# A change to a kernel

A Trainium2 kernel in Tile. Each change is traced through the code before it is run; then its result is given, and at the end why.

## The inputs

From the reference program:

~~~python
D_MODEL = 1024
BATCH = 1
SEQ = 256
DEPTH = 1
ROPE_THETA = 10000.0
NORM_EPS = 1e-6
GN_EPS = 1e-5
RET_HEADS = 4
RET_DK = 64
RET_DV = 128
RET_CHUNK = 128
NSA_HEADS = 8
NSA_KV_HEADS = 2
NSA_DK = 64
NSA_GROUP = NSA_HEADS // NSA_KV_HEADS
CMP_BLOCK = 32
CMP_STRIDE = 16
CMP_HID = 256
SLC_BLOCK = 64
SLC_TOPK = 16
SLC_LOCAL = 2
WINDOW = 512
NSA_QBLOCK = 128
SEL_BIG = 1e9
NEG = -1e30
D_RET = RET_HEADS * RET_DV
D_NSA = NSA_HEADS * NSA_DK
D_MIX = D_RET + D_NSA
RET_QK = RET_HEADS * RET_DK
NSA_KV = NSA_KV_HEADS * NSA_DK
NSA_GATES = 3 * NSA_HEADS
SPLITS = [RET_QK, RET_QK, D_RET, D_RET, D_NSA] + [NSA_KV] * 6 + [NSA_GATES]
IN_COLS = sum(SPLITS)
D_FF = 2816
CONV_WIDTH = 3
HGRN_HEADS = 8
HGRN_DK = 128
HGRN_DV = D_MODEL // HGRN_HEADS
HGRN_KEY_WIDTH = HGRN_HEADS * HGRN_DK
HGRN_WIDTH = HGRN_HEADS * HGRN_DV
HGRN_CHUNK = 64
HYENA_WIDTH = D_MODEL
HYENA_SHORT = 3
HYENA_BANDS = 16
HYENA_EMB = 1 + 2 * HYENA_BANDS
HYENA_FILTER_HIDDEN = 64
PEER_HEADS = 8
def setup_inputs(seed=0):
    out = dict(first_inputs(seed))
    for name, value in second_inputs(seed + 1).items():
        if name != "x":
            out[name + "_2"] = value
    return out
def setup_inputs(seed=0):
    import zlib
    import numpy as np
    out = dict(_drawn_inputs(seed))
    spreads = {}
    factors = {'ret_gn_w': 3.49,
     'cmp_k_pos': 46.385,
     'cmp_v_pos': 5.25,
     'norm_mix_post': 3.033,
     'norm_ffn_pre': 3.095,
     'norm_ffn_post': 4.147,
     'norm_mix_g_2': 7.52,
     'hgrn_lb_logits_2': 8.0,
     'hgrn_norm_g_2': 41.799,
     'hyena_conv_b_2': 31.188,
     'filt_w1_2': 3.268,
     'filt_b1_2': 8.0,
     'filt_freq1_2': 8.0,
     'filt_w2_2': 3.158,
     'filt_b2_2': 8.0,
     'filt_freq2_2': 8.0,
     'filt_w3_2': 2.987,
     'filt_decay_2': 8.0,
     'norm_ffn_g_2': 50.008,
     'norm_final_g_2': 22.667}
    for name, (base, spread) in spreads.items():
        noise = np.random.default_rng([zlib.crc32(name.encode()), seed]).standard_normal(out[name].shape)
        drawn = base * np.exp(spread * noise) if base else spread * noise
        out[name] = __import__('jax').numpy.asarray(drawn.astype(out[name].dtype))
    for name, factor in factors.items():
        out[name] = (out[name] * factor).astype(out[name].dtype)
    return out
~~~

## The kernel

This version passes the check below. Parts that the changes do not touch are left out, as marked.

~~~python
import math
from contextlib import ExitStack
import numpy as np
import concourse.bass as bass
import concourse.tile as tile
from concourse import mybir
from concourse._compat import with_exitstack
import concourse._compat as _compat
def _warn_once_fixed(msg, *args, **kwargs):
    kwargs.pop("level", None)
    pass
_compat.warn_once_per_call_stack = _warn_once_fixed
_compat.log.warn_once_per_call_stack = _warn_once_fixed
try:
    import concourse.bass as _b
    _b.log.warn_once_per_call_stack = _warn_once_fixed
except Exception:
    pass
F32 = mybir.dt.float32
F32R = mybir.dt.float32r
BF = mybir.dt.bfloat16
I32 = mybir.dt.int32
U32 = mybir.dt.uint32
AF = mybir.ActivationFunctionType
OP = mybir.AluOpType
AX = mybir.AxisListType
PS = bass.MemoryType.PSUM
T = 256
D = 1024
NEG = -1e30
def _consts():
# ... lines 32 to 40 left out
    def rope(pos):
        ang = (pos.astype(f)[None, :] * inv[(p % 32)][:, None]).astype(f)
        return np.cos(ang).astype(f), (np.sin(ang) * sign[:, None]).astype(f)
# ... lines 44 to 50 left out
    dec = np.where(diff[:, None, :] >= 0,
                   np.exp(lg[None, :, None].astype(np.float64) * np.maximum(diff, 0)[:, None, :]), 0.0)
    c["decay"] = (dec * 0.125).astype(f).reshape(128, 1024)
    t = np.arange(T).reshape(2, 128).T
    valid = (np.arange(16)[None, None, :] * 16 + 31 <= t[:, :, None]) & (np.arange(16) < 15)
# ... lines 56 to 105 left out
    def pack_a(w, cols):
        wc = w[:, np.concatenate(cols)].reshape(8, 128, len(cols), 128)
        return np.ascontiguousarray(wc.transpose(2, 1, 0, 3)).reshape(len(cols), 128, 1024)
    def pack_b(w):
        k, n = w.shape
        wc = w.reshape(k // 256, 2, 128, n // 512, 512)
        return np.ascontiguousarray(wc.transpose(3, 0, 2, 1, 4)).reshape(n // 512, k // 256, 128, 1024)
# ... lines 113 to 172 left out
def tile_block(ctx: ExitStack, tc: tile.TileContext, a, out):
    nc = tc.nc
    E = ctx.enter_context
    cons = E(tc.tile_pool(name="cons", bufs=1))
    wp = E(tc.tile_pool(name="wp", bufs=1))
    hpool = E(tc.tile_pool(name="hT", bufs=1))
    xst = ExitStack()
    act = xst.enter_context(tc.tile_pool(name="act", bufs=1))
    psum = E(tc.tile_pool(name="psum", bufs=1, space=PS))
    NRAW, NHI = 4, 3
    def pmm(shape, dt=F32):
        return psum.tile(shape, dt, name="mm", bufs=4)
    def pax(shape, dt=F32):
        return psum.tile(shape, dt, name="ax", bufs=4)
    ident = cons.tile([128, 128], F32, name="ident")
    mhalf = cons.tile([128, 8], F32, name="mhalf")
    nc.vector.memset(mhalf, -0.5)
    def f32(ap):
        return ap.bitcast(F32)
    sides = []
    def pump(n):
        while n > 0 and sides:
            try:
                next(sides[0])
                n -= 1
            except StopIteration:
                sides.pop(0)
    def beside(gen):
        sides.append(gen)
        return gen
    def finish(gen):
        while gen in sides:
            pump(1)
    def flush():
        pump(1 << 30)
    def zipped(*gens):
        gens = list(gens)
        while gens:
            for g in list(gens):
                try:
                    yield next(g)
                except StopIteration:
                    gens.remove(g)
    cnt = [0]
    def chunk(src, n=1024, pool_lo=0.0, gate=None):
        r = wp.tile([128, n], F32, name="wraw", bufs=NRAW)
        nc.sync.dma_start(r, src)
        hi = wp.tile([128, n], F32R, name="whi", bufs=NHI)
        if gate is not None:
            nc.vector.tensor_copy(hi[:, 0:1], gate[0][:, 0:1])
        nc.scalar.activation(hi, r, AF.Copy)
        lo = wp.tile([128, n], F32R, name="wlo", bufs=3)
        if gate is not None:
            nc.vector.tensor_copy(lo[:, 0:1], gate[1][:, 0:1])
        cnt[0] += 1
        eng = nc.gpsimd if (cnt[0] * pool_lo) % 1.0 + pool_lo >= 1.0 else nc.vector
        eng.tensor_tensor(lo, r, f32(hi), OP.subtract)
        return hi, lo
    def split(hi, lo, src):
        nc.scalar.activation(hi, src, AF.Copy)
        nc.vector.tensor_tensor(lo, src, f32(hi), OP.subtract)
    def lin_a(ps, w, xs, pool=None):
        (wh, wl), (xh, xl) = w, xs
        for k in range(8):
            s = slice(k * 128, k * 128 + 128)
            nc.tensor.matmul(ps, wh[:, s], xh[:, k, :], start=(k == 0), stop=False)
            nc.tensor.matmul(ps, wh[:, s], xl[:, k, :], start=False, stop=False)
        for k in range(8):
            s = slice(k * 128, k * 128 + 128)
            nc.tensor.matmul(ps, wl[:, s], xh[:, k, :], start=False, stop=(k == 7))
    def lin_b(ps2, w, xs, k0, nk, first, last, n=512, tiles=(0, 1)):
        (wh, wl), (xh, xl) = w, xs
        for i in tiles:
            ti = slice(i * 128, i * 128 + 128)
            for q, (wt, xt) in enumerate(((wh, xh), (wh, xl), (wl, xh))):
                for k in range(nk):
                    nc.tensor.matmul(ps2[i], xt[:, k0 + k, ti], wt[:, k * n:(k + 1) * n],
                                     start=(first and q == 0 and k == 0),
                                     stop=(last and q == 2 and k == nk - 1))
    def bcast_row(name):
        src = a[name]
        t = act.tile([128, D], F32, name="nw", bufs=2)
        nc.sync.dma_start(t, bass.AP(tensor=src.tensor, offset=src.offset, ap=[[0, 128], [1, D]]))
        return t
    def rstd_of(ss, n, scale, eps):
        nc.vector.tensor_scalar(ss, ss, scale, eps, op0=OP.mult, op1=OP.add)
        r = cons.tile([128, n], F32, name="rstd", bufs=4)
        nc.gpsimd.tensor_tensor(r, ss, mhalf[:, :n], OP.pow)
        return r
    junk = act.tile([128, D], BF, name="junk")
    def rstd_sum(ss):
        nc.vector.tensor_tensor(ss[:, 0:1], ss[:, 0:1], ss[:, 1:2], OP.add)
        return rstd_of(ss[:, 0:1], 1, 1.0 / D, 1e-6)
    def square_sum(ss, h, src):
        nc.scalar.activation(junk[:, :512], src, AF.Square, accum_out=ss[:, h:h + 1])
    def half(h):
        return slice(h * 512, h * 512 + 512)
    class Norm:
        def __init__(self, x, nw):
            self.x, self.nw = x, nw
            self.hi = hpool.tile([128, 8, T], F32R, name="hThi", bufs=1)
            self.lo = hpool.tile([128, 8, T], F32R, name="hTlo", bufs=1)
            self.ss, self.xw, self.dg = {}, {}, {}
        def square(self, i, h):
            if i not in self.ss:
                self.ss[i] = cons.tile([128, 2], F32, name="ss", bufs=4)
            square_sum(self.ss[i], h, self.x[:, i, half(h)])
        def weigh(self, i):
            self.xw[i] = act.tile([128, D], F32, name="xn", bufs=2)
            for h in range(2):
                nc.vector.tensor_tensor(self.xw[i][:, half(h)], self.x[:, i, half(h)], self.nw[:, half(h)], OP.mult)
        def ready(self, i):
            r = rstd_sum(self.ss[i])
            self.dg[i] = act.tile([128, 128], F32, name="diag", bufs=2)
            nc.vector.tensor_scalar(self.dg[i], ident, r, None, op0=OP.mult)
        def turn(self, i):
            ti = slice(i * 128, i * 128 + 128)
            for h in range(2):
                p = pax([128, 4, 128])
                for k in range(4):
                    kk = h * 4 + k
                    nc.tensor.matmul(p[:, k, :], self.xw[i][:, kk * 128:kk * 128 + 128], self.dg[i],
                                     start=True, stop=True)
                split(self.hi[:, h * 4:h * 4 + 4, ti], self.lo[:, h * 4:h * 4 + 4, ti], p)
    class Post:
        def __init__(self, x, nw, norm):
            self.x, self.nw, self.norm = x, nw, norm
            self.ss, self.y = {}, {}
        def piece(self, i, h, ps):
            if i not in self.ss:
                self.ss[i] = cons.tile([128, 2], F32, name="ssp", bufs=2)
                self.y[i] = act.tile([128, D], F32, name="xn", bufs=2)
            square_sum(self.ss[i], h, ps)
            nc.vector.tensor_tensor(self.y[i][:, half(h)], ps, self.nw[:, half(h)], OP.mult)
        def finish(self, i):
            r = rstd_sum(self.ss[i])
            for h in range(2):
                xh = self.x[:, i, half(h)]
                nc.vector.scalar_tensor_tensor(xh, self.y[i][:, half(h)], r, xh, op0=OP.mult, op1=OP.add)
                self.norm.square(i, h)
            self.norm.weigh(i)
            self.norm.ready(i)
    drm = E(tc.tile_pool(name="dram", bufs=1, space=bass.MemoryType.DRAM))
    kfd = drm.tile([8, 128, 512], F32, name="kfd")
    abs_, dftws = [], []
    def filters(fp):
        dftw = fp.tile([128, 2, 2, 128], F32, name="dftw")
        nc.sync.dma_start(dftw, a["dft"][:, 0:512].rearrange("p (c i f) -> p c i f", c=2, i=2))
        dftws.append(dftw)
        tcol = fp.tile([128, 4], F32, name="ftcol")
        nc.sync.dma_start(tcol, a["tcol"])
        fvec = fp.tile([64, 4], F32, name="fvec")
        nc.sync.dma_start(fvec, a["fvec"])
        fw1 = fp.tile([33, 64], F32, name="fw1")
        nc.sync.dma_start(fw1, a["fw1"])
        fw2 = fp.tile([64, 64], F32, name="fw2")
        nc.sync.dma_start(fw2, a["fw2"])
        zT = fp.tile([33, T], F32, name="zT")
        nc.sync.dma_start(zT, a["zT"])
        hid = zT
        for l, wt in enumerate((fw1, fw2)):
            p = pax([128, T])
            nc.tensor.matmul(p[:64], wt, hid, start=True, stop=True)
            y = fp.tile([64, T], F32, name="siny")
            nc.vector.tensor_scalar(y, p[:64], fvec[:, 2 * l:2 * l + 1], fvec[:, 2 * l + 1:2 * l + 2],
                                    op0=OP.add, op1=OP.mult)
            n = fp.tile([64, T], F32, name="sinn", bufs=1)
# ... lines 340 to 347 left out
            hid = fp.tile([64, T], F32, name=f"fhid{l}")
# ... lines 349 to 351 left out
        for j in range(8):
            w3 = fp.tile([64, 2, 128], F32, name="fw3", bufs=2)
            nc.sync.dma_start(w3, a["fw3"][j].rearrange("p (d c) -> p d c", d=2))
            dec = fp.tile([128, 2, 128], F32, name="fdec", bufs=2)
# ... lines 356 to 360 left out
            win = fp.tile([128, 2, 2, 128], F32, name="fwin", bufs=1)
# ... lines 362 to 367 left out
            ab = fp.tile([128, 2, 2, 128], F32, name="fab", bufs=4)
            nc.gpsimd.tensor_tensor(ab[:, 0], win[:, :, 1], win[:, :, 0], OP.add)
            nc.gpsimd.tensor_tensor(ab[:, 1], win[:, :, 1], win[:, :, 0], OP.subtract)
            abs_.append(ab)
            yield
    def spectra(fp):
        for j in range(8):
# ... lines 375 to 379 left out
            od = fp.tile([128, 2, 2, 128], F32, name="fod", bufs=2)
            nc.scalar.activation(od, pk, AF.Copy)
            kf = fp.tile([128, 2, 2, 128], F32, name="fkf", bufs=1)
            nc.gpsimd.tensor_tensor(kf[:, 0], od[:, 0], od[:, 1], OP.add)
            nc.gpsimd.tensor_tensor(kf[:, 1], od[:, 0], od[:, 1], OP.subtract)
            nc.sync.dma_start(kfd[j], kf.rearrange("p a b c -> p (a b c)"))
            yield
    warm = act.tile([128, 512], BF, name="nw", bufs=2)
    nc.gpsimd.memset(warm, 0.0)
    wps = pax([128, 512])
    for _ in range(16):
        nc.tensor.matmul(wps, warm[:, :128], warm, start=True, stop=True)
    x = act.tile([128, 2, D], F32, name="x", bufs=1)
# ... lines 393 to 410 left out
    fpool = fst.enter_context(tc.tile_pool(name="filt", bufs=1))
    filt, specs = filters(fpool), spectra(fpool)
    def way_out(src, nk, xT, post, ahead, aside):
        for hf in range(2):
            pp = [pmm([128, 512]) for _ in range(2)]
            n = nk - hf * NHI
            for c in range(n):
                w = ahead.pop(0) if ahead else chunk(src[hf, c])
                lin_b(pp, w, xT, c * 2, 2, c == 0, c == nk - 1)
                aside(hf, c)
            if hf == 0:
                for i in range(2):
                    post.piece(i, 0, pp[i])
        flush()
        ws = [(c, chunk(src[1, c])) for c in range(n, nk)]
        for i in range(2):
# ... lines 427 to 430 left out
    def turned(nrm):
        next(specs)
        nrm.turn(0)
        for _ in range(3):
            next(specs)
        nrm.turn(1)
        return nrm.hi, nrm.lo
    b1 = ExitStack()
    pool = b1.enter_context(tc.tile_pool(name="b1", bufs=1))
    rope = pool.tile([128, 672], F32, name="rope")
    perm, cosT, sinT = rope[:, 0:128], rope[:, 128:384], rope[:, 384:640]
    ccos, csin = rope[:, 640:656], rope[:, 656:672]
    decay = pool.tile([128, 4, T], F32, name="decay")
    nsac = pool.tile([128, 232], F32, name="nsac")
# ... lines 445 to 447 left out
    cmask = pool.tile([128, 128], BF, name="cmask")
    identb = pool.tile([128, 128], BF, name="identb")
    gnw = pool.tile([128, 4], F32, name="gnw")
    qk = pool.tile([128, 10, T], F32, name="qk")
    silT = pool.tile([128, 4, T], F32, name="silT")
    vb = pool.tile([128, 2, 768], F32, name="vb")
    gate = pool.tile([128, 2, 24], F32, name="gate")
    mixT = (pool.tile([128, 8, T], F32R, name="mixhi"), pool.tile([128, 8, T], F32R, name="mixlo"))
    kc = pool.tile([128, 2, 128], F32, name="kc")
    nc.gpsimd.memset(kc, 0.0)
    vch = pool.tile([128, 8, 64], F32, name="vch")
    flat = {}
    for s in "kv":
        pos = pool.tile([128, 2, 16], F32, name=f"pos{s}")
        fl = pool.tile([128, 16, 2, 16], F32, name=f"flat{s}")
        nc.gpsimd.memset(fl, 0.0)
        flat[s] = (fl, pos)
    def tables():
        nc.sync.dma_start(rope, a["rope"])
        yield
        nc.sync.dma_start(decay, a["decay"].rearrange("p (h t) -> p h t", h=4))
        nc.sync.dma_start(nsac, a["nsa"])
        nc.sync.dma_start(gnw, a["gnw"])
        for s in "kv":
            nc.sync.dma_start(flat[s][1], a[f"c{s}pos"].rearrange("p (b j) -> p b j", b=2))
        nc.vector.tensor_copy(identb, ident)
        nc.vector.tensor_copy(cmask, nsac[:, 0:128])
        yield
    def rope_to(dst, src_ps, n, cos, sin):
        q = pool.tile([128, T], F32, name="qraw", bufs=2)
        nc.scalar.activation(q[:, :n], src_ps, AF.Copy)
        late.append((rope_rest, (dst, q, n, cos, sin)))
    def catch_up():
        while late:
            f, args = late.pop(0)
            f(*args)
    late = []
    def rope_rest(dst, q, n, cos, sin):
        p2 = pax([128, T])
        nc.tensor.matmul(p2[:, :n], perm, q[:, :n], start=True, stop=True)
        t1 = pool.tile([128, T], F32, name="rt1", bufs=2)
        nc.gpsimd.tensor_tensor(t1[:, :n], q[:, :n], cos, OP.mult)
        t2 = pool.tile([128, T], F32, name="rt2", bufs=2)
        nc.vector.tensor_tensor(t2[:, :n], p2[:, :n], sin, OP.mult)
        nc.vector.tensor_tensor(dst, t1[:, :n], t2[:, :n], OP.add)
    def proj_v():
        pv = [[pmm([128, 512]) for _ in range(2)] for _ in range(2)]
        for k in range(8):
            wh, wl = pre[k] if k < 2 else chunk(a["wb1"][k], 792)
            for i in range(2):
                ti = slice(i * 128, i * 128 + 128)
# ... lines 499 to 502 left out
            if k > 2:
                pump(1)
        for i in range(2):
            nc.scalar.activation(gate[:, i, :], pv[i][1][:, 256:280], AF.Sigmoid)
            nc.vector.tensor_copy(vb[:, i, 0:512], pv[i][0])
            nc.vector.tensor_copy(vb[:, i, 512:768], pv[i][1][:, 0:256])
    def proj(j, bank=pmm):
        w = chunk(a["wa1"][j])
        ps = bank([128, T])
        lin_a(ps, w, hT)
        catch_up()
        if j < 10:
            rope_to(qk[:, j, :], ps, T, cosT, sinT)
        elif j < 12:
            fl, pos = flat["kv"[j - 10]]
            v = ps.rearrange("p (n a b) -> p a n b", a=8, b=2)
            for g in range(2):
                gs_ = slice(g * 64, g * 64 + 64)
                for par in range(2):
                    for half in range(2):
                        hs = slice(half * 8, half * 8 + 8)
                        nc.vector.tensor_tensor(
                            fl[par * 64:par * 64 + 64, hs, g, 0:15], v[gs_, :, half:half + 15, par],
                            pos[gs_, par, hs].unsqueeze(2).to_broadcast([64, 8, 15]), OP.add)
        else:
            h = j - 12
            nc.scalar.activation(decay[:, h, :], ps, AF.Copy)
            nc.vector.tensor_scalar(silT[:, h, :], ps, gnw[:, h:h + 1], None, op0=OP.mult)
    def compress():
        hidT, w2 = {}, {}
        for s in "kv":
            fl, pos = flat[s]
            ph = pax([128, 256])
            for c in range(4):
                w1 = wp.tile([128, 4, 256], F32, name="wraw", bufs=NRAW)
# ... lines 538 to 542 left out
            part = pool.tile([128, 256], F32, name="hidp")
# ... lines 544 to 546 left out
            for c in range(2):
                nc.tensor.matmul(pt[:, c, :], part[:, c * 128:c * 128 + 128], stack, start=True, stop=True)
            hidT[s] = pool.tile([128, 2, 2, 16], F32, name=f"hidT{s}")
            nc.scalar.activation(hidT[s].rearrange("p c g n -> p c (g n)"), pt, AF.Gelu_apprx_tanh)
            w2[s] = pool.tile([128, 2, 64], F32, name=f"w2{s}")
            nc.sync.dma_start(w2[s], a[f"c{s}w2"].rearrange("p (c d) -> p c d", c=2))
            yield
        pk = pax([128, 32])
        for dup in range(2):
            for c in range(2):
                nc.tensor.matmul(pk[dup * 64:dup * 64 + 64], w2["k"][:, c, :],
                                 hidT["k"][:, c].rearrange("p g n -> p (g n)"), start=(c == 0), stop=(c == 1))
        ct = pool.tile([128, 2, 16], F32, name="ct")
        st = pool.tile([128, 2, 16], F32, name="st")
        nc.gpsimd.tensor_copy(ct, ccos.unsqueeze(1).to_broadcast([128, 2, 16]))
        nc.gpsimd.tensor_copy(st, csin.unsqueeze(1).to_broadcast([128, 2, 16]))
        fl2 = lambda t: t.rearrange("p g n -> p (g n)")
        rope_to(kc[:, :, 0:16], pk.rearrange("p (g n) -> p g n", g=2), 32, ct, st)
        yield
        catch_up()
        pvc = pax([128, 64])
        hv4 = pool.tile([128, 2, 2, 4, 16], F32, name="hv4")
        for c in range(2):
            nc.vector.tensor_copy(hv4[:, c], hidT["v"][:, c].unsqueeze(2).to_broadcast([128, 2, 4, 16]))
            nc.tensor.matmul(pvc, hv4[:, c].rearrange("p g r n -> p (g r n)"), w2["v"][:, c, :],
                             start=(c == 0), stop=(c == 1))
        nc.vector.tensor_tensor(vch, pvc.unsqueeze(1).to_broadcast([128, 8, 64]),
                                hmask.unsqueeze(2).to_broadcast([128, 8, 64]), OP.mult)
        yield
    ret = []
    ROWS = (slice(0, 64), slice(64, 128))
    def retain():
        s0 = pool.tile([128, 4, T], F32, name="rs0")
        s1 = pool.tile([128, 4, 128], F32, name="t2k", bufs=2)
        for dst, t0, n in ((s0, 0, T), (s1, 128, 128)):
            p = [pax([128, 2, n]) for _ in range(2)]
            for pr in range(2):
                for hh, q in enumerate(ROWS):
                    nc.tensor.matmul(p[hh][:, pr, :], qk[q, 2 + pr, t0:t0 + 128], qk[q, pr, t0:t0 + n],
                                     start=True, stop=True)
            for hh in range(2):
                nc.vector.tensor_tensor(dst[:, hh::2, :], p[hh], decay[:, hh::2, 0:n], OP.mult)
            yield
        for i in range(2):
            po = pax([128, 4, 128])
            for h in range(4):
                nc.tensor.matmul(po[:, h, :], s0[:, h, i * 128:i * 128 + 128], vb[:, 0, h * 128:h * 128 + 128],
                                 start=True, stop=(i == 0))
                if i:
                    nc.tensor.matmul(po[:, h, :], s1[:, h, :], vb[:, 1, h * 128:h * 128 + 128],
                                     start=False, stop=True)
            mu = pool.tile([128, 4], F32, name="mu", bufs=2)
            nc.vector.tensor_reduce(mu, po, AX.X, OP.add)
            nc.vector.tensor_scalar(mu, mu, 1.0 / 128, None, op0=OP.mult)
            cen = pool.tile([128, 4, 128], F32, name="cen", bufs=2)
            nc.vector.tensor_tensor(cen, po, mu.unsqueeze(2).to_broadcast([128, 4, 128]), OP.subtract)
            sq = pool.tile([128, 4, 128], F32, name="t2k", bufs=2)
            nc.scalar.activation(sq, cen, AF.Square)
            va = pool.tile([128, 4], F32, name="va", bufs=2)
            nc.vector.tensor_reduce(va, sq, AX.X, OP.add)
            r = rstd_of(va, 4, 1.0 / 128, 1e-5)
            nc.vector.tensor_tensor(cen, cen, r.unsqueeze(2).to_broadcast([128, 4, 128]), OP.mult)
            ret.append(cen)
            yield
    def retain_out():
        for _ in range(4):
            yield
        for i in range(2):
            pt = pax([128, 4, 128])
            for h in range(4):
                nc.tensor.transpose(pt[:, h, :], ret[i][:, h, :], ident)
            ti = slice(i * 128, i * 128 + 128)
            y = pool.tile([128, 4, 128], F32, name="t2k", bufs=2)
            nc.vector.tensor_tensor(y, pt, silT[:, :, ti], OP.mult)
            split(mixT[0][:, 0:4, ti], mixT[1][:, 0:4, ti], y)
            yield
    ecs, pcTs, pOs, sms, PTs = {}, {}, {}, {}, {}
    def attend_cmp(i, bank=pax):
        ti = slice(i * 128, i * 128 + 128)
        ec = pool.tile([128, 8, 16], F32, name="ec", bufs=2)
        pc = [bank([128, 4, 128]) for _ in range(2)]
        for b in range(4):
            for g, q in enumerate(ROWS):
                nc.tensor.matmul(pc[g][:, b, :], qk[q, 4 + b, ti], kc[q, g, :], start=True, stop=True)
        for g in range(2):
            nc.vector.tensor_tensor(ec[:, g * 4:g * 4 + 4], pc[g][:, :, 0:16],
                                    nvalid[:, i].unsqueeze(1).to_broadcast([128, 4, 16]), OP.add)
        yield
        cm = pool.tile([128, 8], F32, name="cm", bufs=2)
        nc.vector.tensor_reduce(cm, ec, AX.X, OP.max)
        nc.vector.tensor_tensor(ec, ec, cm.unsqueeze(2).to_broadcast([128, 8, 16]), OP.subtract)
        nc.scalar.activation(ec, ec, AF.Exp, scale=0.125)
        nc.vector.tensor_tensor(ec, ec, valid[:, i].unsqueeze(1).to_broadcast([128, 8, 16]), OP.mult)
        nc.vector.tensor_reduce(cm, ec, AX.X, OP.add)
        nc.vector.tensor_scalar(cm, cm, 1e-30, None, op0=OP.max)
        nc.vector.reciprocal(cm, cm)
        nc.vector.tensor_tensor(cm, cm, gate[:, i, 0:8], OP.mult)
        nc.vector.tensor_tensor(ec, ec, cm.unsqueeze(2).to_broadcast([128, 8, 16]), OP.mult)
        ecs[i] = ec
        yield
    def turn_cmp(i):
        ec = ecs[i]
        pct = pax([128, 128])
        nc.tensor.transpose(pct, ec.rearrange("p h n -> p (h n)"), ident)
        pcTs[i] = pool.tile([128, 128], F32, name="pcT", bufs=2)
        nc.vector.tensor_copy(pcTs[i], pct)
        yield
    def scores(i, bp):
        ti = slice(i * 128, i * 128 + 128)
        n = (i + 1) * 128
        if bp == 0:
            sms[i] = [pool.tile([128, 2, 4, 2], F32, name=nm_, bufs=2) for nm_ in ("sm", "nm", "mx")]
        sm, nm, mx = sms[i]
        PT = pool.tile([128, 2, 2, 2, T], F32, name="P", bufs=2)
        PTs[i, bp] = PT
        bs = slice(bp * 2, bp * 2 + 2)
        for bb in range(2):
            b = bp * 2 + bb
            ps = [pax([128, 2, T]) for _ in range(2)]
            for g, q in enumerate(ROWS):
                nc.tensor.matmul(ps[g][:, :, :n], qk[q, 4 + b, ti], qk[q, 8:10, 0:n], start=True, stop=False)
            for p in ps:
                nc.tensor.matmul(p[:, :, n - 128:n], identb, cmask.unsqueeze(1).to_broadcast([128, 2, 128]),
                                 start=False, stop=True)
            for g, p in enumerate(ps):
                nc.vector.tensor_reduce(mx[:, g, b, :], p[:, :, :n], AX.X, OP.max)
                nc.vector.tensor_scalar(nm[:, g, b, :], mx[:, g, b, :], -0.125, None, op0=OP.mult)
                for j in range(2):
                    nc.scalar.activation(PT[:, g, bb, j, :n], p[:, j, :n], AF.Exp, bias=nm[:, g, b, j:j + 1],
                                         scale=0.125, accum_out=sm[:, g, b, j:j + 1])
                yield
        nc.vector.tensor_scalar(sm[:, :, bs], sm[:, :, bs], 1e-30, None, op0=OP.max)
        nc.vector.reciprocal(sm[:, :, bs], sm[:, :, bs])
        for g in range(2):
            nc.vector.tensor_tensor(
                sm[:, g, bs], sm[:, g, bs],
                gate[:, i, 8:24].rearrange("p (j h) -> p h j", j=2)[:, g * 4 + bp * 2:g * 4 + bp * 2 + 2], OP.mult)
        for g in range(2):
            for bb in range(2):
                (nc.gpsimd if bb else nc.vector).tensor_tensor(
                    PT[:, g, bb, :, :n], PT[:, g, bb, :, :n],
                    sm[:, g, bp * 2 + bb, :].unsqueeze(2).to_broadcast([128, 2, n]), OP.mult)
        yield
    def values(i, bp, bank=pmm):
        ti = slice(i * 128, i * 128 + 128)
        PT = PTs[i, bp]
        if bp == 0:
            pOs[i] = pmm([128, 4, 128])
        pO = pOs[i]
        bs = slice(bp * 2, bp * 2 + 2)
        units = [(j, s) for j in range(2) for s in range(i + 1)]
        prev = None
        for u in range(len(units) + 1):
            cur = None
            if u < len(units):
                j, s = units[u]
                p = bank([128, 2, 2, 128])
                for g in range(2):
                    for bb in range(2):
                        nc.tensor.transpose(p[:, g, bb, :], PT[:, g, bb, j, s * 128:s * 128 + 128], ident)
                tt = pool.tile([128, 2, 2, 128], F32, name="PTt", bufs=2)
                if u % 2 == 0:
                    nc.scalar.activation(tt, p, AF.Copy)
                else:
                    nc.vector.tensor_copy(tt, p)
                cur = (j, s, tt)
            if prev:
                j, s, tt = prev
                c0 = 512 + j * 128
                for g, q in enumerate(ROWS):
                    nc.tensor.matmul(pO[q, bs, :], vb[:, s, c0 + g * 64:c0 + g * 64 + 64], tt[:, g],
                                     start=(u == 1), stop=False)
            prev = cur
            yield
        for b in range(bp * 2, bp * 2 + 2):
            for g, q in enumerate(ROWS):
                nc.tensor.matmul(pO[q, b, :], vch[:, g * 4 + b, :], pcTs[i], start=False, stop=(b % 2 == 1))
        if bp == 1:
            split(mixT[0][:, 4:8, ti], mixT[1][:, 4:8, ti], pO)
        yield
    beside(tables())
    proj_v()
    flush()
    proj(10, pax)
    proj(11, pax)
    beside(compress())
    for j in (0, 2, 1, 3):
        proj(j)
        pump(2)
    catch_up()
    beside(retain())
    for j in (8, 9, 4, 5, 6, 7):
        proj(j)
        pump(3)
        if j in (8, 4):
            next(filt)
    flush()
    proj(12)
    proj(13)
    next(filt)
    for group, j in ((zipped(attend_cmp(0), attend_cmp(1, pmm), scores(0, 0)), 14),
                     (zipped(scores(0, 1), values(0, 0), turn_cmp(0), turn_cmp(1)), 15),
                     (zipped(scores(1, 0), values(0, 1)), 0),
                     (zipped(scores(1, 1), values(1, 0), retain_out()), 0)):
        beside(group)
        if j == 14:
            flush()
            proj(j, pax)
        elif j == 15:
            pump(6)
            next(filt)
            flush()
            proj(j, pax)
            nc.scalar.activation(decay, decay, AF.Sigmoid)
            nc.gpsimd.tensor_tensor(silT, silT, decay, OP.mult)
        else:
            flush()
            next(filt)
    ahead = [chunk(a["wo1"][0, 0]), chunk(a["wo1"][0, 1])]
    nw = bcast_row("norm_mix_post")
    beside(values(1, 1, pax))
    nrm = Norm(x, bcast_row("norm_ffn_pre"))
    post = Post(x, nw, nrm)
    def aside(hf, c):
        if hf == 0:
            pump(3)
            if c == 1:
                flush()
    way_out(a["wo1"], 4, mixT, post, ahead, aside)
    b1.close()
    hT = turned(nrm)
    with tc.tile_pool(name="ffn", bufs=1) as pool:
        cw = pool.tile([128, 44, 3], F32, name="cw")
        nc.sync.dma_start(cw, a["fconv"].rearrange("p (b k) -> p b k", k=3))
        gT = (pool.tile([128, 22, T], F32R, name="ghi"), pool.tile([128, 22, T], F32R, name="glo"))
        for j in range(22):
            ys = []
            for s in range(2):
                b = 2 * j + s
                w = chunk(a["wup"][b], pool_lo=0.4 if b >= 4 else 0.0, gate=nrm.dg if b == 0 else None)
                ps = pmm([128, T])
                lin_a(ps, w, hT)
                y = pool.tile([128, T], F32, name="y", bufs=4)
                nc.scalar.activation(y, ps, AF.Copy, scale=cw[:, b, 2:3])
                nc.vector.scalar_tensor_tensor(y[:, 1:], ps[:, :T - 1], cw[:, b, 1:2], y[:, 1:],
                                               op0=OP.mult, op1=OP.add)
                nc.vector.scalar_tensor_tensor(y[:, 2:], ps[:, :T - 2], cw[:, b, 0:1], y[:, 2:],
                                               op0=OP.mult, op1=OP.add)
                ys.append(y)
            gl = pool.tile([128, T], F32, name="gl", bufs=1)
            nc.scalar.activation(gl, ys[0], AF.Gelu_apprx_tanh)
            gv = pool.tile([128, T], F32, name="gv", bufs=2)
            nc.vector.tensor_tensor(gv, gl, ys[1], OP.mult)
            split(gT[0][:, j, :], gT[1][:, j, :], gv)
        beside(filt)
        nw = bcast_row("norm_ffn_post")
        nrm = Norm(x, bcast_row("norm_mix_g_2"))
        way_out(a["wdn"], 11, gT, Post(x, nw, nrm), [], lambda hf, c: pump(c % 2))
    hT = turned(nrm)
    fst.close()
    mx = ExitStack()
    pool = mx.enter_context(tc.tile_pool(name="mix", bufs=1))
    dft = pool.tile([128, 2, 2, 2, 128], F32, name="dft")
    nc.sync.dma_start(dft, a["dft"].rearrange("p (d c i f) -> p d c i f", d=2, c=2, i=2))
    yaT = (pool.tile([128, 8, T], F32R, name="yahi"), pool.tile([128, 8, T], F32R, name="yalo"))
    ybT = (pool.tile([128, 8, T], F32R, name="ybhi"), pool.tile([128, 8, T], F32R, name="yblo"))
    small = pool.tile([128, 128], F32, name="small")
    hconv = small[:, 0:96].rearrange("p (j s k) -> p j s k", j=8, s=3)
    hbias, hng = small[:, 96:104], small[:, 104:105]
    nc.sync.dma_start(small[:, 0:96], a["hconv"])
    nc.sync.dma_start(hbias, a["hbias"])
    nc.sync.dma_start(hng, a["hng"])
    lbl = pool.tile([128, 2, 8], F32, name="lbl")
    nc.sync.dma_start(lbl, a["lbl"].rearrange("p (r h) -> p r h", r=2))
    lb = pool.tile([128, 2, 8], F32, name="lb")
    lm = pool.tile([128, 8], F32, name="lm")
    nc.vector.tensor_tensor(lm, lbl[:, 0], lbl[:, 1], OP.max)
    nc.vector.tensor_tensor(lbl, lbl, lm.unsqueeze(1).to_broadcast([128, 2, 8]), OP.subtract)
    nc.scalar.activation(lbl, lbl, AF.Exp)
    nc.vector.tensor_tensor(lm, lbl[:, 0], lbl[:, 1], OP.add)
    nc.vector.reciprocal(lm, lm)
    nc.vector.tensor_tensor(lb[:, 0], lbl[:, 0], lm, OP.mult)
    nc.vector.tensor_scalar(lb[:, 1], lb[:, 0], -1.0, 1.0, op0=OP.mult, op1=OP.add)
    hg = ExitStack()
    hp = hg.enter_context(tc.tile_pool(name="hgrn", bufs=1))
    lvm = hp.tile([128, 2, 5, 16], BF, name="lvm")
    lt = hp.tile([128, 160], F32, name="lt")
    nc.sync.dma_start(lt, a["lvmask"])
    nc.vector.tensor_copy(lvm.rearrange("p d l t -> p (d l t)"), lt)
    S = hp.tile([128, 2, 4, 128], F32, name="S")
    Sd = hp.tile([128, 2, 4, 32], F32, name="Sd")
    S_x = [hp.tile([128, 4, 128], F32, name=f"Sx{dr}") for dr in range(2)]
    def gated(dst, ps, n):
        sg = hp.tile([128, 512], F32, name="hsg", bufs=2)
        nc.scalar.activation(sg[:, :n], ps, AF.Sigmoid)
        nc.vector.tensor_tensor(dst, ps, sg[:, :n], OP.mult)
    def tree(q, fk):
        QA = [hp.tile([128, 4, T], F32, name=f"QA{dr}") for dr in range(2)]
        TT = [hp.tile([128, 4, T], F32, name=f"TT{dr}") for dr in range(2)]
        KB, Tm, off = [k for _, k in fk], [f for f, _ in fk], [0, 0]
        tiles = [(i, h) for i in range(2) for h in range(4)]
        nc.gpsimd.tensor_tensor(TT[0], KB[0], KB[1], OP.add)
        for dr in range(2):
            nc.vector.tensor_tensor(QA[dr], q, Tm[dr], OP.mult)
        yield
        def within(p, k, x):
            for i, h in tiles:
                for b in range(4):
                    t = slice(i * 128 + b * 32, i * 128 + b * 32 + 32)
                    nc.tensor.matmul(p[b * 32:b * 32 + 32, i, h, :], k[:, h, t], x[:, h, t], start=True, stop=True)
# ... lines 857 to 860 left out
        for l in range(8):
            m = 1 << l
            if l < 5:
# ... lines 864 to 866 left out
                for dr in range(2):
# ... lines 868 to 870 left out
                    nc.vector.copy_predicated(sub(Sd), msk.unsqueeze(1).to_broadcast([128, 8, nb, m]), sub(p[:, dr]))
            elif l < 7:
                p = pax([128, 2, 4, m])
                nb = 128 // m
# ... lines 875 to 879 left out
                for b in range(nb):
                    c = b ^ 1
                    nc.scalar.activation(S[b * m:b * m + m, :, :, c * m:c * m + m], p[b * m:b * m + m], AF.Copy)
            else:
                for dr in range(2):
                    p = pax([128, 4, 128])
# ... lines 886 to 889 left out
                for b in range(4):
                    c = slice(b * 32, b * 32 + 32)
                    nc.gpsimd.tensor_copy(S[c, :, :, c], Sd[c])
                yield
                return
# ... lines 895 to 909 left out
    def outs(gq, i, vt, og):
# ... lines 911 to 917 left out
        sq = hp.tile([128, 4, 128], F32, name="hsg", bufs=2)
        nc.scalar.activation(sq, po, AF.Square)
        va = hp.tile([128, 4], F32, name="ova", bufs=2)
        nc.vector.tensor_reduce(va, sq, AX.X, OP.add)
        r = rstd_of(va, 4, 1.0 / 128, 1e-6)
        on = hp.tile([128, 4, 128], F32, name="on", bufs=2)
# ... lines 924 to 935 left out
    def hgrn_proj(gq, kind):
        if kind == 0:
            hg_state["q"], hg_state["fk"] = hp.tile([128, 4, T], F32, name="hq", bufs=1), []
        else:
            hg_state["fk"].append((hp.tile([128, 4, T], F32, name=f"hf{kind - 1}", bufs=1),
                                   hp.tile([128, 4, T], F32, name=f"hk{kind - 1}", bufs=1)))
        for h in range(4):
            hd = gq * 4 + h
            b = gq * 12 + kind * 4 + h
            w = chunk(a["wa2"][b], gate=nrm.dg if b == 0 else None)
            ps = pmm([128, T])
            lin_a(ps, w, hT)
            if kind == 0:
                gated(hg_state["q"][:, h, :], ps, T)
            else:
                F, KB = hg_state["fk"][kind - 1]
                sp = hp.tile([128, 512], F32, name="hsg", bufs=2)
                nc.scalar.activation(sp[:, :T], ps, AF.Sigmoid)
                nc.scalar.activation(sp[:, T:], ps, AF.Sigmoid, scale=-1.0)
                nc.scalar.activation(F[:, h, :], sp[:, :T], AF.Identity, scale=lb[:, 1, hd:hd + 1],
                                     bias=lb[:, 0, hd:hd + 1])
                nc.scalar.activation(KB[:, h, :], sp[:, T:], AF.Copy, scale=lb[:, 1, hd:hd + 1])
            pump(2)
    def hgrn_values(gq):
        vt = hp.tile([128, 2, 512], F32, name="hv", bufs=1)
        og = hp.tile([128, 2, 512], F32, name="hog", bufs=1)
        for which in range(2):
            pp = [pmm([128, 512]) for _ in range(2)]
            for c in range(4):
                w = chunk(a["wb2"][which * 2 + gq, c])
                lin_b(pp, w, hT, c * 2, 2, c == 0, c == 3)
                pump(1)
            for i in range(2):
                if which == 0:
                    nc.scalar.activation(vt[:, i, :], pp[i], AF.Copy)
                else:
                    gated(og[:, i, :], pp[i], 512)
        return vt, og
    gt = [[act.tile([128, D], F32, name=nm, bufs=2) for _ in range(2)] for nm in ("nw", "xn")]
    def gates(gi):
        for hf in range(2):
            pp = [pmm([128, 512]) for _ in range(2)]
            for c in range(4):
                w = chunk(a["wb2"][4 + gi * 2 + hf, c])
                lin_b(pp, w, hT, c * 2, 2, c == 0, c == 3)
                pump(1)
            for i in range(2):
                nc.scalar.activation(gt[gi][i][:, half(hf)], pp[i], AF.Sigmoid)
    def hyena(j, xs):
        split2 = lambda t: t.rearrange("p (s a) -> p a s", a=2)
        u = pool.tile([128, 2, 128], F32, name="hu", bufs=2)
# ... lines 987 to 995 left out
        ut = pool.tile([128, 2, 128], F32, name="hut", bufs=1)
# ... lines 997 to 1005 left out
        od = pool.tile([128, 2, 128], F32, name="hod", bufs=1)
        nc.scalar.activation(od, pu[:, 1], AF.Copy)
        X = pool.tile([128, 2, 2, 128], F32, name="hb", bufs=3)
        nc.vector.tensor_tensor(X[:, 0], pu[:, 0], od, OP.add)
        nc.vector.tensor_tensor(X[:, 1], pu[:, 0], od, OP.subtract)
        t1 = pool.tile([128, 2, 2, 128], F32, name="hb", bufs=3)
        t2 = pool.tile([128, 2, 2, 128], F32, name="hb", bufs=3)
# ... lines 1013 to 1015 left out
        Y = pool.tile([128, 2, 2, 128], F32, name="hb", bufs=3)
        nc.vector.tensor_tensor(Y[:, :, 0], t1[:, :, 0], t1[:, :, 1], OP.subtract)
        nc.vector.tensor_tensor(Y[:, :, 1], t2[:, :, 0], t2[:, :, 1], OP.add)
        Z = pool.tile([128, 2, 2, 128], F32, name="hb", bufs=3)
# ... lines 1020 to 1026 left out
    def load_kf(j):
        kf = pool.tile([128, 2, 2, 128], F32, name="kf", bufs=2)
        nc.sync.dma_start(kf.rearrange("p a b c -> p (a b c)"), kfd[j])
        return kf
    def hyena_out():
        split2 = lambda t: t.rearrange("p (s a) -> p a s", a=2)
        j, xs, u, Z = outs_.pop(0)
        py = pax([128, 2, 128])
        for i in range(2):
            for ri in range(2):
                nc.tensor.matmul(py[:, i, :], Z[:, i, ri, :], dft[:, 1, ri, i, :], start=(ri == 0), stop=(ri == 1))
        y = pool.tile([128, T], F32, name="hyy", bufs=1)
        nc.vector.scalar_tensor_tensor(u, u, hbias[:, j:j + 1], py, op0=OP.mult, op1=OP.add)
        nc.vector.tensor_tensor(split2(y), u, split2(xs[0]), OP.mult)
        split(ybT[0][:, j, :], ybT[1][:, j, :], y)
    def hyena_proj(j):
# ... lines 1043 to 1045 left out
        for s in range(3):
            w = chunk(a["wa2"][24 + 3 * j + s])
            ps = pmm([128, T])
            lin_a(ps, w, hT)
            pump(2)
            y = pool.tile([128, T], F32, name=f"hy{s}", bufs=3 if s == 0 else 2)
            cw = hconv[:, j, s]
# ... lines 1053 to 1055 left out
            xs.append(y)
        hy_gens.append(beside(hyena(j, xs)))
    hy_gens = []
    vo = {}
# ... lines 1060 to 1064 left out
    hyena_proj(2)
    tree_ = beside(tree(hg_state["q"], hg_state["fk"]))
    vo[0] = hgrn_values(0)
    beside(zipped(*(outs(0, i, *vo[0]) for i in range(2))))
    gates(0)
    hgrn_proj(1, 0)
# ... lines 1071 to 1074 left out
    hyena_proj(4)
    flush()
    tree_ = beside(tree(hg_state["q"], hg_state["fk"]))
    vo[1] = hgrn_values(1)
    beside(zipped(*(outs(1, i, *vo[1]) for i in range(2))))
    gates(1)
    hyena_proj(5)
    hyena_proj(6)
    hyena_proj(7)
    flush()
    hyena_out()
    hg.close()
    with tc.tile_pool(name="mrg", bufs=1) as mp:
        mT = (mp.tile([128, 8, T], F32R, name="mThi"), mp.tile([128, 8, T], F32R, name="mTlo"))
        for hf in range(2):
            hs = slice(hf * 512, hf * 512 + 512)
            pp = {}
            for bi, (wn, yT) in enumerate((("w_branch_a_2", yaT), ("w_branch_b_2", ybT))):
                pp[bi] = [pmm([128, 512]) for _ in range(2)]
                for c in range(4):
                    w = chunk(a[wn][hf, c])
# ... lines 1096 to 1107 left out
        for hf in range(2):
            hs = slice(hf * 512, hf * 512 + 512)
            pp = [pmm([128, 512]) for _ in range(2)]
            for c in range(4):
                w = chunk(a["w_out_2"][hf, c])
# ... lines 1113 to 1119 left out
    mx.close()
    acc = [[pmm([128, 512]) for _ in range(2)] for _ in range(2)]
    for i in range(2):
        for hf in range(2):
# ... lines 1124 to 1128 left out
    pc = E(tc.tile_pool(name="peer", bufs=1))
    iota = pc.tile([128, 128, 4], BF, name="iota")
    nc.gpsimd.iota(iota, pattern=[[1, 128], [0, 4]], base=0, channel_multiplier=0, allow_small_or_imprecise_dtypes=True)
    iota1 = pc.tile([128, 128], BF, name="iota1")
    nc.gpsimd.iota(iota1, pattern=[[1, 128]], base=0, channel_multiplier=0, allow_small_or_imprecise_dtypes=True)
    i1T = pc.tile([128, T, 4], BF, name="i1T")
    i2T = pc.tile([128, T], BF, name="i2T")
    gT = pc.tile([128, 3, T], BF, name="gTt")
    NG0 = 48
    gs = [None, None]
    g0 = E(tc.tile_pool(name="gs0", bufs=1))
    gs[0] = g0.tile([128, NG0, T], F32, name="gs0")
    def gs_of(i1):
        return gs[0][:, i1, :] if i1 < NG0 else gs[1][:, i1 - NG0, :]
    def halves(b):
        r = [(0, min(b, NG0), 0)]
        if b > NG0:
            r.append((0, b - NG0, 1))
        return r
    def rests(b):
        return [(b - NG0, 128 - NG0, 1)] if b < 128 else []
    CAND = [(0, 1, 16), (1, 1, 8), (2, 1, 5), (3, 1, 4), (4, 1, 3), (5, 3, 2), (8, 8, 1)]
    NCD = 50
    tk = ExitStack()
    tp = tk.enter_context(tc.tile_pool(name="topk", bufs=1))
    subk = tp.tile([128, 16, 128], F32, name="subk")
    nc.sync.dma_start(subk, a["subk"].rearrange("p (h n) -> p h n", h=16))
    rows = tp.tile([128, 3, 16, 8], BF, name="rows")
    sizes = [nb for _, na, nb in CAND for _ in range(na)]
    for r in range(16):
        nc.gpsimd.memset(rows[:, 0, r], float(sum(sizes[:r])))
        nc.gpsimd.memset(rows[:, 1, r], float(sizes[r - 1] if r else 0))
        nc.gpsimd.memset(rows[:, 2, r], float(r))
    xz = [tp.tile([128, 2, 17, 8], BF, name=f"xz{i}") for i in range(2)]
    for i in range(2):
        nc.gpsimd.memset(xz[i][:, :, 0], 0.0)
    s16 = [tp.tile([128, 8, 2, 16], F32, name=f"s16{i}") for i in range(2)]
    x16 = [tp.tile([128, 8, 2, 16], U32, name=f"x16{i}") for i in range(2)]
    def first_tops(z, sc):
        h, pp_ = z // 2, z % 2
        for r in range(2):
            for i in range(2):
                v8, x8 = s16[i][:, h, pp_, r * 8:r * 8 + 8], x16[i][:, h, pp_, r * 8:r * 8 + 8]
                nc.vector.max(v8, sc[:, i, :])
                nc.vector.max_index(x8, v8, sc[:, i, :])
                if r == 0:
                    nc.vector.match_replace(sc[:, i, :], v8, sc[:, i, :], -3.0e38)
    def key_scores(z, qh):
        p = pax([128, 2, 128])
        for i in range(2):
            nc.tensor.matmul(p[:, i, :], qh[:, i * 128:i * 128 + 128], subk[:, z, :], start=True, stop=True)
        sc = tp.tile([128, 2, 128], F32, name="sc", bufs=3)
        nc.scalar.activation(sc, p, AF.Copy)
        first_tops(z, sc)
    qhs = []
    for z in range(16):
        w = chunk(a["wq"][z], pool_lo=1.0 if z else 0.0)
        ps = pax([128, T])
        lin_a(ps, w, hT)
        if qhs:
            key_scores(z - 1, qhs.pop())
        qh = tp.tile([128, T], F32, name="qh", bufs=2)
        nc.scalar.activation(qh, ps, AF.Copy)
        qhs.append(qh)
    def topk():
# ... lines 1194 to 1198 left out
        def total(dst, mark, w):
            m = tp.tile(steps, BF, name="sums", bufs=2)
            nc.vector.tensor_tensor(m, mark, w.unsqueeze(2).to_broadcast(steps), OP.mult)
            n = 8
            while n > 1:
                m2 = tp.tile([128, n, 16, 8], BF, name=f"sums{n}")
                mm = m.rearrange("p (n two) k h -> p n two k h", two=2)
                nc.vector.tensor_tensor(m2, mm[:, :, 0], mm[:, :, 1], OP.add)
                m, n = m2, n // 2
            nc.vector.tensor_tensor(dst, m[:, 0], m[:, 1], OP.add)
        for i in range(2):
            cs = tp.tile([128, 8, NCD], F32, name="cs")
# ... lines 1211 to 1219 left out
            ts = tp.tile([128, 8, 16], F32, name="ts", bufs=2)
            px = tp.tile([128, 8, 16], U32, name="px")
# ... lines 1222 to 1230 left out
            sx = tp.tile([128, 8, 16], F32, name="sx", bufs=2)
            nc.vector.tensor_tensor(sx, ts, ts[:, :, 0].unsqueeze(2).to_broadcast([128, 8, 16]), OP.subtract)
            pb = tp.tile([128, 16, 8], BF, name="pb")
            nc.vector.tensor_copy(pb, px.rearrange("p h k -> p k h"))
            nc.vector.tensor_copy(xz[i][:, :, 1:], x16[i].rearrange("p h s k -> p s k h"))
            dx = tp.tile([128, 2, 16, 8], BF, name="dx")
            nc.vector.tensor_tensor(dx, xz[i][:, :, 1:], xz[i][:, :, :16], OP.subtract)
            yield
            fi = tp.tile([128, 2, 16, 8], F32, name="fi", bufs=2)
            mark = tp.tile(steps, BF, name="mark", bufs=2)
# ... lines 1241 to 1243 left out
            start = tp.tile([128, 16, 8], BF, name="start")
# ... lines 1245 to 1249 left out
            mark = tp.tile(steps, BF, name="mark", bufs=2)
# ... lines 1251 to 1256 left out
            sm = tp.tile([128, 8], F32, name="smx")
            sk = tp.tile([128, 16, 8], F32, name="sk", bufs=2)
# ... lines 1259 to 1264 left out
        for i in range(2):
# ... lines 1266 to 1273 left out
            rest = tp.tile([128, 128], F32, name="grest")
# ... lines 1275 to 1282 left out
    def u_blocks(b0, n, per):
        for i1 in range(b0, b0 + n):
# ... lines 1285 to 1288 left out
            if t:
                gl = oh[0].tile([128, T], F32, name="gl", bufs=1)
# ... lines 1291 to 1293 left out
                nc.vector.tensor_tensor(g[:, :t], g[:, :t], gl[:, :t], OP.mult)
            else:
                nc.scalar.activation(g, ps, AF.Gelu_apprx_tanh)
            done["blocks"] = i1 + 1
            pump(per(i1 - b0))
    def weigh():
        def prep(t0):
# ... lines 1301 to 1304 left out
            o1 = oh[0].tile([128, 2, 4, 128], BF, name="o1", bufs=2)
# ... lines 1306 to 1308 left out
            o2 = oh[0].tile([128, 3, 2, 128, 4], BF, name="o2", bufs=2)
# ... lines 1310 to 1335 left out
    def v_blocks(last):
        def terms(i1):
            aa = oh[0].tile([128, 2, T], F32R, name="aa", tag="o1", bufs=2)
            ah, al = aa[:, 0], aa[:, 1]
            split(ah, al, gs_of(i1))
            wh, wl = chunk(a["pv"][i1])
            return (wh, ah), (wh, al), (wl, ah)
        def add(i, hf, wt, at, stop=False):
            nc.tensor.matmul(acc[i][hf], at[:, i * 128:i * 128 + 128], wt[:, hf * 512:hf * 512 + 512],
                             start=False, stop=stop)
# ... lines 1346 to 1351 left out
        for i in range(2):
            for hf in range(2):
                for n, (wt, at) in enumerate(both):
                    add(i, hf, wt, at, n == 5)
                last(i, hf)
    beside(topk())
    u_blocks(0, NG0, lambda k: 1)
    flush()
    tk.close()
    g1 = E(tc.tile_pool(name="gs1", bufs=1))
    gs[1] = g1.tile([128, 128 - NG0, T], F32, name="gs1")
    oh[0] = E(tc.tile_pool(name="oh", bufs=1))
    beside(weigh())
    u_blocks(NG0, 128 - NG0, lambda k: min(33, (k + 1) * 33 // 79) - min(33, k * 33 // 79))
    flush()
    ys = [oh[0].tile([128, 1536], F32, name="o2", bufs=2) for _ in range(2)]
    nwf = [y[:, D:] for y in ys]
# ... lines 1369 to 1371 left out
    ss = cons.tile([128, 2, 2], F32, name="ssf")
    sq = oh[0].tile([128, 512], BF, name="gl", bufs=1)
    def last(i, hf):
        hs, y = slice(hf * 512, hf * 512 + 512), ys[i]
        nc.scalar.activation(sq, acc[i][hf], AF.Square, accum_out=ss[:, i, hf:hf + 1])
        nc.vector.tensor_tensor(y[:, hs], acc[i][hf], nwf[hf], OP.mult)
        if hf == 0:
            return
        nc.vector.tensor_tensor(ss[:, i, 0:1], ss[:, i, 0:1], ss[:, i, 1:2], OP.add)
        r = rstd_of(ss[:, i, 0:1], 1, 1.0 / D, 1e-6)
        nc.vector.tensor_scalar(y[:, :512], y[:, :512], r, None, op0=OP.mult)
        nc.scalar.activation(y[:, 512:D], y[:, 512:D], AF.Copy, scale=r)
        for h, eng in ((0, nc.sync), (1, nc.scalar)):
            eng.dma_start(out[i * 128:i * 128 + 128, h * 512:h * 512 + 512], y[:, h * 512:h * 512 + 512])
    v_blocks(last)
def kernel(**inputs):
# ... lines 1388 to 1393 left out
    for name, v in prepare(inputs).items():
        v = np.ascontiguousarray(v)
        arrays[f"in_{name}_dram"] = v
        aps[name] = nc.dram_tensor(f"in_{name}_dram", v.shape, _mybir.dt.from_np(v.dtype), kind="ExternalInput").ap()
    out = nc.dram_tensor("out_0_dram", (T, D), _mybir.dt.float32, kind="ExternalOutput").ap()
# ... lines 1399 to 1403 left out
~~~

## The check

Each version is built for the chip and then run in the instruction-level simulator with its race detector on. The run must end, and the outputs must be finite and agree with the reference within bounds. A version can fail by a data race, a semaphore race, a deadlock, NaN or inf, wrong values, a read of memory that it has not written, or a refusal by the build. The simulator fills memory that was never written with NaN and refuses most reads of bytes that still belong to an earlier tile. Tile gives a tile its slot at its first write; tiles of one tag take their slots in the order in which the code first writes them, while other ready work may be reordered; a deadlock over slots is found when the kernel is built.

## Change 1, to the kernel above

~~~diff
--- before.py
+++ after.py
@@ -609,8 +609,6 @@
             ret.append(cen)
             yield
     def retain_out():
-        for _ in range(4):
-            yield
         for i in range(2):
             pt = pax([128, 4, 128])
             for h in range(4):
@@ -744,24 +742,23 @@
     proj(12)
     proj(13)
     next(filt)
-    for group, j in ((zipped(attend_cmp(0), attend_cmp(1, pmm), scores(0, 0)), 14),
-                     (zipped(scores(0, 1), values(0, 0), turn_cmp(0), turn_cmp(1)), 15),
-                     (zipped(scores(1, 0), values(0, 1)), 0),
-                     (zipped(scores(1, 1), values(1, 0), retain_out()), 0)):
-        beside(group)
-        if j == 14:
-            flush()
-            proj(j, pax)
-        elif j == 15:
-            pump(6)
-            next(filt)
-            flush()
-            proj(j, pax)
-            nc.scalar.activation(decay, decay, AF.Sigmoid)
-            nc.gpsimd.tensor_tensor(silT, silT, decay, OP.mult)
-        else:
-            flush()
-            next(filt)
+    beside(zipped(attend_cmp(0), attend_cmp(1, pmm), scores(0, 0)))
+    flush()
+    next(filt)
+    proj(14, pax)
+    beside(zipped(scores(0, 1), values(0, 0), turn_cmp(0), turn_cmp(1)))
+    flush()
+    next(filt)
+    proj(15, pax)
+    nc.scalar.activation(decay, decay, AF.Sigmoid)
+    nc.gpsimd.tensor_tensor(silT, silT, decay, OP.mult)
+    beside(retain_out())
+    flush()
+    beside(zipped(scores(1, 0), values(0, 1)))
+    flush()
+    next(filt)
+    beside(zipped(scores(1, 1), values(1, 0)))
+    flush()
     ahead = [chunk(a["wo1"][0, 0]), chunk(a["wo1"][0, 1])]
     nw = bcast_row("norm_mix_post")
     beside(values(1, 1, pax))
~~~

### Trace

1. The diff, in order.
 - `retain_out`: the `for _ in range(4): yield` is removed. Its body uses PSUM tag `ax`, pool tag `t2k` (bufs 2), `ret`, `silT`, and blocks 0:4 of `mixT`.
 - Loop over groups: unrolled. Group 1 (`attend_cmp` twice, `scores(0, 0)`) is now flush, `next(filt)`, `proj(14, pax)`.
 - Group 2: `pump(6)` goes; now flush, `next(filt)`, `proj(15, pax)`, the sigmoid on `decay`, and the multiply into `silT`.
 - `retain_out` leaves group 4 and runs alone after that multiply.
 - Group 3 keeps flush and `next(filt)`. Group 4 is `scores(1, 1)` and `values(1, 0)`, flush, with no `next(filt)`.

2. Is `retain_out` still a generator, as `beside` and `pump` require? Its body still ends each trip of `for i in range(2)` with `yield`. `pump(1 << 30)` calls `next(sides[0])` for trip 0, trip 1, then meets StopIteration and pops. `sides` is empty beforehand because the flush before `proj(15, pax)` drained group 2, and `filt` is not placed beside until the ffn block.

3. How many times is `filt` advanced before `turned(nrm)`? Before: two for `j in (8, 4)`, one after `proj(13)`, one in the `j == 15` branch, one for each of the two `else` trips: 6. After: 2 + 1, then one after group 1, one after group 2, one after group 3: 6. The totals agree, so `abs_` has as many entries when `spectra` starts, and `beside(filt)` later drains the same remainder.

4. The fourth, fifth and sixth advances each come earlier. Do they overrun `fab` with its 4 slots? The number of yields ahead of the `j` loop lies in left-out lines of `filters`. With two there, six advances write four `fab` tiles and the ring is exactly full. With fewer, a fifth `fab` would wait for a `spectra` read of the first.
 That read depends on `abs_[0]` and the filter tables, as far as printed lines show. Suppose a waiting add did stall the GpSimd queue for good. With no early yields the fifth advance stood, before the change, ahead of group 4, whose `scores(1, 1)` has GpSimd multiplies on `PT`; these feed `values(1, 1, pax)` and the rest. A version known to finish excludes that stall. With one early yield, the fifth `fab` moves from after group 4 to after group 3, and that argument alone does not cover it; the scheduler may still place other ready GpSimd work first. The unseen yields leave a small residue here.

5. Does `retain_out` read finished `silT`? `y` comes from `nc.vector.tensor_tensor(y, pt, silT[:, :, ti], OP.mult)`, all four heads. Heads 0 and 1 are written by `proj(12)` and `proj(13)`, head 2 by `proj(14, pax)`, head 3 by `proj(15, pax)`, each through `silT[:, h, :]`. Then `nc.gpsimd.tensor_tensor(silT, silT, decay, OP.mult)` is issued, and only after it `beside(retain_out())`. Tile tracks that RAW from GpSimd to VectorE and supplies the wait. Had the generator been flushed before that multiply, the gate would be missing; it is not.

6. Does anything still need the old `decay` mask? `retain` reads `decay[:, hh::2, 0:n]` in its first two steps. `beside(retain())` is drained before `proj(12)`. `proj` writes `decay[:, h, :]` for h = 0..3 after it, then the sigmoid covers the whole tile. That order is intact.

7. Are both `ret` entries present and unharmed? `retain` appends `cen` for i = 0 and i = 1; tag `cen` has 2 slots and no third tile. Both remain until the transposes. The transposes read fp32 `ret[i][:, h, :]` against fp32 `ident` and write `pt` [128, 4, 128], 2 KiB, one bank. Four separate 128-column outputs fill it with no accumulation, so the zero-region clearing that the Trainium skill's PSUM page describes clears bits and leaves the earlier columns' data.

8. `t2k`: first writes run s1, sq(0), sq(1), y(0), y(1) over two slots. The i = 1 matmuls on `s1` precede sq(1) because `cen` needs `po`. sq(0)'s reader is the reduce into `va`, and sq(1)'s likewise. All those readers were issued in `retain`, so no cycle.

9. PSUM across the move. `pOs[0]` is allocated in `values(0, 0)` from `mm` and stays live until `split(mixT[0][:, 4:8, ti], ...)` in `values(0, 1)`. Does `retain_out` between them want an `mm` slot? It calls `pax` only, two tiles of four. Preceding `ax` tiles (`scores(0, 1)`, `turn_cmp`, the `filt` step, `proj(15, pax)`) have their evacuations already issued. `pOs[0]` therefore holds one `mm` slot idle, and three remain for group 3's transposes, of which `prev` and `cur` need two. No wait on itself.

10. Group 4 without `retain_out`: `scores(1, 1)` writes a `P` tile in the slot of `PTs[0, 1]`, last read by `values(0, 1)` in group 3; `values(1, 0)` reads `PTs[1, 0]` from group 3 and `pcTs[1]`, set by `turn_cmp(1)` in group 2. Neither reads blocks 0:4 of `mixT`. First trip of `values(1, 0)` is unit (0, 0), last is the trip with u = 4, where only `prev` remains; unchanged.

11. Consumers of `mixT`: `way_out` reads all blocks through `lin_b`, issued after `ahead`. Blocks 0:4 come from `retain_out` for i = 0 and 1, columns 0:128 and 128:256, now earlier. Blocks 4:8 come from `values`, the last at `beside(values(1, 1, pax))`, unchanged. The slices are disjoint.

12. Group 2 without `pump(6)`: the former pump and flush drained the same generator; only the `filt` step's place moves. `late` is empty by then: `catch_up()` in `proj(12)` emptied it, and `j >= 12` adds nothing.

13. Weighing: the same work is emitted with a permuted order. The riskiest new access is `retain_out` reading `silT` right behind its in-place GpSimd multiply, closed by that multiply standing before `beside(retain_out())`. The residue is the unseen yields of `filters`, where a slot deadlock would be the fault. The forecast is a pass.

Verdict before the run: it passes the check (chance of passing: 93 in 100).

### Result

The version passed the check.

## Why change 1 passed

A near version read memory that it had not written, or went out of bounds:

~~~text
RuntimeError: Attempt to read data for sbuf tensor qk_180 (id: 34) accessed memory that's uninitialized
~~~

From that version to this one:

~~~diff
--- before.py
+++ after.py
@@ -740,17 +740,23 @@
             next(filt)
     flush()
+    proj(12)
+    proj(13)
     next(filt)
-    for group, j in ((zipped(attend_cmp(0), attend_cmp(1, pmm), scores(0, 0)), 12),
-                     (zipped(scores(0, 1), values(0, 0), turn_cmp(0), turn_cmp(1)), 13),
-                     (zipped(scores(1, 0), values(0, 1)), 14),
-                     (zipped(scores(1, 1), values(1, 0)), 15)):
-        beside(group)
-        flush()
-        if j > 12:
-            next(filt)
-        proj(j, pax)
+    beside(zipped(attend_cmp(0), attend_cmp(1, pmm), scores(0, 0)))
+    flush()
+    next(filt)
+    proj(14, pax)
+    beside(zipped(scores(0, 1), values(0, 0), turn_cmp(0), turn_cmp(1)))
+    flush()
+    next(filt)
+    proj(15, pax)
     nc.scalar.activation(decay, decay, AF.Sigmoid)
     nc.gpsimd.tensor_tensor(silT, silT, decay, OP.mult)
     beside(retain_out())
+    flush()
+    beside(zipped(scores(1, 0), values(0, 1)))
+    flush()
+    next(filt)
+    beside(zipped(scores(1, 1), values(1, 0)))
     flush()
     ahead = [chunk(a["wo1"][0, 0]), chunk(a["wo1"][0, 1])]
~~~

The easiest break is the delayed RoPE. For `j < 10`, `proj` ends in `rope_to`, which copies the projection into `q` and appends `(rope_rest, (dst, q, n, cos, sin))` to `late`; block j of `qk` is written when a later `catch_up()` runs. The projection loop ends with j = 7, so after it `late` still holds the writer of `qk[:, 7, :]`. The following `flush()` drains generators, not `late`.

In the passing version `proj(12)` stands before the first group, and its `catch_up()` emits that write. `attend_cmp` then reads `qk[q, 4 + b, ti]` for b = 0 to 3, that is blocks 4 to 7.

The near version starts `attend_cmp(0)` and `attend_cmp(1, pmm)` and flushes them before its next `proj`, which is j = 12 inside the group loop. At b = 3 block 7 has no writer yet in program order, so Tile has no write to order the read behind. The message names `qk_180` as uninitialized; it prints no slice, but of the blocks that this group reads (4 to 9) only block 7 is still unwritten, since `proj(7)` itself caught up block 6 and the earlier calls the rest.

The rule is in the code: a deferred write exists only once `catch_up()` has run. The change itself is sound because `retain_out()` is started after all four `silT` blocks and the gate multiply, and each generator keeps its producers ahead of it.

On a chip. No chip run of this version is shown, and a pass in the simulator leaves that open.

The trace in hindsight. The forecast was right. Steps 5 to 8 and 10 to 11 close the moved reads of `silT`, `ret`, `t2k`, `P` and `mixT`. Step 12 names the line that matters, "`catch_up()` in `proj(12)` emptied it", but uses it only for group 2 and does not connect it to block 7 read by `attend_cmp`.

Step 9 is false in "of which `prev` and `cur` need two": those names carry `tt`, an SBUF tile. The PSUM demand is two `p` tiles over `values(0, 1)`, one per unit, so three free slots still suffice.

Step 4 rested on left-out yields in `filters`; the pass settles that the build found no deadlock over `fab`, whatever their number.

To carry over. When projections that flush a deferred list are moved past their consumers, check which entry is still in the list, here the writer of the last `qk` block, and that a `catch_up()` runs before the first read.
